# A change to a kernel

A Trainium2 kernel in raw Bass for eight cores. Each change is traced through the code before it is run; then its result is given, and at the end why.

## The inputs

From the reference program:

~~~python
D_MODEL = 1024
BATCH = 8
SEQ = 2048
DEPTH = 2
DEC_BATCH = 128
DEC_SEQ = 8
PAST_LEN = 16384
SSM_GROUP_CH = 16
SSM_WIDTH = D_MODEL // 2
SSM_GROUPS = SSM_WIDTH // SSM_GROUP_CH
SSM_STATE = 64
DT_MIN = 1e-3
DT_MAX = 1e-1
GMLP_HEADS = 4
GMLP_CHUNK = 128
GMLP_WIDTH = D_MODEL // 4
GMLP_HEAD_DIM = GMLP_WIDTH // GMLP_HEADS
POOL_WINDOWS = (2, 4, 8, 16)
POOL_GROUPS = len(POOL_WINDOWS)
POOL_WIDTH = D_MODEL // 2
POOL_GROUP_CH = POOL_WIDTH // POOL_GROUPS
POOL_PAST = max(POOL_WINDOWS) - 1
N_BRANCH = 3
IN_COLS = SSM_WIDTH + 2 * GMLP_WIDTH + POOL_WIDTH + N_BRANCH * D_MODEL
D_FF = ((8 * D_MODEL) // 3 + 127) // 128 * 128
FFN_CONV = 3
LN_EPS = 1e-5
ALPHA = (2 * DEPTH) ** 0.25
BETA = (8 * DEPTH) ** -0.25
def setup_inputs(seed: int = 0) -> dict:
    key = jax.random.key(seed)
    ks = iter(jax.random.split(key, 40))
    def nrm(shape, scale=1.0):
        return jax.random.normal(next(ks), shape, jnp.float32) * scale
    L = DEPTH
    G, N, C = SSM_GROUPS, SSM_STATE, SSM_GROUP_CH
    F2 = 2 * D_FF
    return {
        'x_prompt': nrm((BATCH, SEQ, D_MODEL)),
        'x_sample': nrm((DEC_BATCH, DEC_SEQ, D_MODEL)),
        'state_ssm_re': nrm((L, DEC_BATCH, G, N), 0.1),
        'state_ssm_im': nrm((L, DEC_BATCH, G, N), 0.1),
        'state_pool': nrm((L, DEC_BATCH, POOL_PAST, POOL_WIDTH)),
        'state_ffn_conv': nrm((L, DEC_BATCH, FFN_CONV - 1, F2)),
        'w_in': nrm((L, D_MODEL, IN_COLS), D_MODEL ** -0.5),
        'b_gate': nrm((L, N_BRANCH, D_MODEL), 0.01),
        'ssm_a_re': -0.5 + nrm((L, G, N), 0.01),
        'ssm_a_im': math.pi * jnp.arange(N, dtype=jnp.float32) + nrm((L, G, N), 0.01),
        'ssm_log_step': jax.random.uniform(next(ks), (L, G), jnp.float32,
                                           math.log(DT_MIN), math.log(DT_MAX)),
        'ssm_b_re': nrm((L, G, N, C), (2 * C) ** -0.5),
        'ssm_b_im': nrm((L, G, N, C), (2 * C) ** -0.5),
        'ssm_c_re': nrm((L, G, C, N), (2 * N) ** -0.5),
        'ssm_c_im': nrm((L, G, C, N), (2 * N) ** -0.5),
        'ssm_d': nrm((L, G, C)),
        'ssm_w_glu': nrm((L, SSM_WIDTH, SSM_WIDTH), SSM_WIDTH ** -0.5),
        'ssm_b_glu': nrm((L, SSM_WIDTH), 0.01),
        'gmlp_ln_g': 1.0 + nrm((L, GMLP_WIDTH), 0.05),
        'gmlp_ln_b': nrm((L, GMLP_WIDTH), 0.01),
        'gmlp_w_s': nrm((L, GMLP_HEADS, GMLP_CHUNK, GMLP_CHUNK), GMLP_CHUNK ** -0.5),
        'gmlp_b_s': 1.0 + nrm((L, GMLP_HEADS, GMLP_CHUNK), 0.1),
        'pool_w': nrm((L, POOL_GROUPS, POOL_GROUP_CH, POOL_GROUP_CH), POOL_GROUP_CH ** -0.5),
        'pool_scale': 1.0 + nrm((L, POOL_WIDTH), 0.1),
        'w_br_ssm': nrm((L, SSM_WIDTH, D_MODEL), SSM_WIDTH ** -0.5),
        'w_br_gmlp': nrm((L, GMLP_WIDTH, D_MODEL), GMLP_WIDTH ** -0.5),
        'w_br_pool': nrm((L, POOL_WIDTH, D_MODEL), POOL_WIDTH ** -0.5),
        'w_o': nrm((L, D_MODEL, D_MODEL), BETA * D_MODEL ** -0.5),
        'ln1_g': 1.0 + nrm((L, D_MODEL), 0.05),
        'ln1_b': nrm((L, D_MODEL), 0.01),
        'ffn_w_up': nrm((L, D_MODEL, F2), D_MODEL ** -0.5),
        'ffn_conv_w': nrm((L, FFN_CONV, F2), FFN_CONV ** -0.5),
        'ffn_conv_b': nrm((L, F2), 0.01),
        'ffn_w_down': nrm((L, D_FF, D_MODEL), BETA * D_FF ** -0.5),
        'ln2_g': 1.0 + nrm((L, D_MODEL), 0.05),
        'ln2_b': nrm((L, D_MODEL), 0.01),
    }
~~~

## The kernel

This version passes the check below. Parts that the changes do not touch are left out, as marked.

~~~python
import math
from contextlib import ExitStack
import numpy as np
import concourse.bass as bass
import concourse.mybir as mybir
from concourse.bass_utils import run_bass_kernel_spmd
F32 = mybir.dt.float32
BF16 = mybir.dt.bfloat16
I32 = mybir.dt.int32
AF = mybir.ActivationFunctionType
ALU = mybir.AluOpType
L = 2
# ... lines 13 to 21 left out
NPAIR = 22
# ... lines 23 to 25 left out
HT = [[0, 1], [2, 3, 4]]
# ... lines 27 to 32 left out
class Sems:
    def __init__(self, nc, st, points):
        self.nc, self.st, self.points = nc, st, points
        self.sem, self.count, self.passed = {}, {}, {}
# ... lines 37 to 41 left out
    def n(self, name, *point):
        self.count[name] += 1
        self.passed[(name,) + point] = self.count[name]
        return 1
    def n16(self, name, *point):
        self.count[name] += 16
        self.passed[(name,) + point] = self.count[name]
        return 16
    def at(self, name, *point):
        if self.points is None:
            return 1
        return self.points[(name,) + point]
    def now(self, name):
        return self.count[name]
# ... lines 56 to 74 left out
def build_program():
    points = None
    for final in (False, True):
        nc = bass.Bass("TRN2", target_bir_lowering=False)
        st = ExitStack()
        with st:
            S = Sems(nc, st, points)
            _build(nc, st, S)
            points = S.passed
    return nc, dict(n_sems=len(S.sem))
def _build(nc, st, S):
    pe, act, dve, pool, sp = nc.tensor, nc.scalar, nc.vector, nc.gpsimd, nc.sync
    arena = st.enter_context(nc.sbuf_tensor("arena", [128, 212480 // 4], F32))
    psum = st.enter_context(nc.psum_tensor("psa", [128, 8 * 512], F32))
    n, n16, at, now = S.n, S.n16, S.at, S.now
    PE, ACT, DVE, POOL = S['pe_done'], S['act_done'], S['dve_done'], S['pool_done']
# ... lines 91 to 108 left out
    w_dn = din("w_dn", [L, 128, NPAIR, D])
# ... lines 110 to 136 left out
    hcar = base.alloc([128, 44, 2])
# ... lines 138 to 242 left out
    cpast = blk.alloc([128, 44, 16, 2])
# ... lines 244 to 253 left out
    strips = [blk.alloc([128, 2, 1186]), None]
    cy = [[blk.alloc([128, 512]), blk.alloc([128, 512])], [blk.alloc([128, 512]), None], [None, None]]
    gbuf = Block(arena, Y0, 50688).alloc([128, NPAIR, 1152], BF16)
# ... lines 257 to 260 left out
    strips[1] = blk.alloc([128, 2, 1186])
# ... lines 262 to 271 left out
    def after():
        dve.wait_ge(DVE, now('dve_done'))
    def after_act():
        act.wait_ge(ACT, now('act_done'))
    def vtt(out, a, b, op, *point):
        return dve.tensor_tensor(out, a, b, op).then_inc(DVE, n('dve_done', *point))
# ... lines 278 to 281 left out
        return dve.scalar_tensor_tensor(out, a, s, b, op0, op1).then_inc(DVE, n('dve_done', *point))
    def vcp(out, a, *point):
        return dve.tensor_copy(out, a).then_inc(DVE, n('dve_done', *point))
    def vset(out, v, *point):
        return dve.memset(out, v).then_inc(DVE, n('dve_done', *point))
# ... lines 287 to 321 left out
    def setup():
# ... lines 323 to 325 left out
        vset(ones_bf, 1.0)
        vset(ones_f, 1.0, 'ones')
        pool.wait_ge(DVE, at('dve_done', 'ones'))
        pool.affine_select(tril, ones_f, [[1, 128]], ALU.is_ge, 0.0, base=0,
                           channel_multiplier=-1).then_inc(POOL, n('pool_done', 'tril'))
        pool.wait_ge(POOL, at('pool_done', 'tril'))
        pool.affine_select(identf, tril, [[-1, 128]], ALU.is_ge, 0.0, base=0,
                           channel_multiplier=1).then_inc(POOL, n('pool_done', 'ident'))
        for l in range(L):
            sp.dma_start(out=spm[l], in_=smallp[l]).then_inc(S[f'd_par{l}'], n16(f'd_par{l}'))
        dve.wait_ge(POOL, at('pool_done', 'ident'))
        vcp(identb, identf, 'identb')
        vset(hp, 0.0)
# ... lines 339 to 342 left out
    def build_tables(l):
# ... lines 344 to 352 left out
        def reduce_angle(s0, s1, a, si, *point):
            vts(s0, a, 1.0 / (2 * math.pi), None, ALU.mult, None)
            after()
            vcp(si, s0)
            after()
            vcp(s0, si)
# ... lines 359 to 372 left out
        def b_pool():
            pool.iota(pw[:, 24:32, :].rearrange("p a b -> p (a b)").bitcast(I32), [[1, 128]], base=0,
                      channel_multiplier=0).then_inc(POOL, n('pool_done', 'iota', l))
# ... lines 376 to 395 left out
        def par_dve1():
            dve.wait_ge(POOL, at('pool_done', 'iota', l))
            vcp(iot, pw[:, 24:32, :].rearrange("p a b -> p (a b)").bitcast(I32))
# ... lines 399 to 403 left out
            vset(Wx[:, :, :, 8:15, :], 0.0)
            vset(PAr[:, :, 0:1], 1.0)
            vset(PAi[:, :, 0:1], 0.0)
            vset(PDr[:, :, 8:9], 1.0)
            vset(PDi[:, :, 8:9], 0.0)
# ... lines 409 to 418 left out
        def par_dve2():
# ... lines 420 to 429 left out
            vcp(PDr[:, :, 7], abr)
            vcp(PDi[:, :, 7], abi)
# ... lines 432 to 441 left out
        def par_dve3():
# ... lines 443 to 464 left out
            vcp(a8[l][:, 0], PAr[:, :, 8])
            vcp(a8[l][:, 1], PAi[:, :, 8])
# ... lines 467 to 509 left out
        def mat_pe(h):
# ... lines 511 to 514 left out
            for q in range(4):
# ... lines 516 to 529 left out
                S.passed[('pe_done', 'bTq', l, h, q)] = now('pe_done')
# ... lines 531 to 557 left out
        def turn_dve2(q):
# ... lines 559 to 562 left out
            S.passed[('dve_done', 'tE', l, q)] = now('dve_done')
        class B:
            pass
        B.sp, B.pool, B.par_act1, B.par_act2, B.par_dve = b_sp, b_pool, par_act1, par_act2, par_dve
# ... lines 567 to 570 left out
    def front(l, src, mid):
# ... lines 572 to 574 left out
        key = ('o', l)
# ... lines 576 to 587 left out
        combos = [[(dc, ti) for dc in range(KC) for ti in HT[hf]] for hf in range(2)]
        order3 = (1, 2, 0)
        sid = {}
        for hf in range(2):
# ... lines 592 to 606 left out
        def uc_load(u):
# ... lines 608 to 610 left out
            elif u == 0 and l == 0:
                pool.wait_ge(DVE, at('dve_done', 'tV', l, 1))
            elif u == 0:
                pool.wait_ge(S['d_xo0'], at('d_xo0', 'end', lastkey))
            elif u == 2:
# ... lines 616 to 625 left out
        def prog_pool():
# ... lines 627 to 645 left out
            for m in range(16):
# ... lines 647 to 650 left out
                if m >= 2:
                    dq, hq = (m - 2) % KC, (m - 2) // KC
                    pool.wait_ge(PE, at('pe_done', 'mb', l, sid[(dq, HT[hq][-1], 0)]))
# ... lines 654 to 681 left out
        uorder = [(cc + a, ti) for cc in (0, 2) for ti in HT[0] for a in range(2)]
# ... lines 683 to 686 left out
        def prog_pe():
            def U(hf, cc):
                for ti in HT[hf]:
# ... lines 690 to 703 left out
            def VU(u):
# ... lines 705 to 734 left out
                S.passed[('pe_done', 'V', l, u)] = now('pe_done')
# ... lines 736 to 803 left out
            def merge(dc, ti):
# ... lines 805 to 807 left out
                if ti == HT[hf][0]:
                    pe.wait_ge(S[f'd_wgt{m % 2}'], at(f'd_wgt{m % 2}', l, m))
                    pe.wait_ge(S[f'd_wbt{m % 2}'], at(f'd_wbt{m % 2}', l, m))
                for i in order3:
                    s = sid[(dc, ti, i)]
                    if dc == 0:
                        if i == 1:
                            pe.wait_ge(DVE, at('dve_done', 'yb', l, ti, 1))
                        elif i == 2:
# ... lines 817 to 841 left out
            def wo_step(i, dc):
# ... lines 843 to 846 left out
                if i in (0, 2) and dc == 0:
                    pe.wait_ge(DVE, at('dve_done', 'mgd', l, hf))
# ... lines 849 to 907 left out
            S.passed[('pe_done', 'merged', l)] = now('pe_done')
            wo((2, 3, 4))
            S.passed[('pe_done', 'wo', l)] = now('pe_done')
        def act_U(cc, ti):
# ... lines 912 to 915 left out
            if ti == HT[hf][0]:
                if cc >= 2:
                    act.wait_ge(S[f'd_ud{cc % 2}'], at(f'd_ud{cc % 2}', l, hf * 4 + cc - 2))
                elif hf and cc == 0:
# ... lines 920 to 927 left out
        def prog_act(evac_head):
            def U(hf, cc):
                for ti in HT[hf]:
# ... lines 931 to 1001 left out
            def TH(hf, q):
                w = 2 * NCH[hf]
                table(AF.Gelu_apprx_tanh)
                for oc in range(4):
# ... lines 1006 to 1008 left out
                    elif hf and oc == 0:
# ... lines 1010 to 1012 left out
            def merge(dc, ti):
                c0, w = TILES[ti]
                for i in order3:
# ... lines 1016 to 1019 left out
                    elif s == 0:
# ... lines 1021 to 1112 left out
        def prog_dve():
            def WT():
                dve.wait_ge(S['d_wt'], at('d_wt', l))
                if l == 0:
                    dve.wait_ge(POOL, at('pool_done', 'tril'))
# ... lines 1118 to 1142 left out
            def GB2(t):
# ... lines 1144 to 1150 left out
                elif l:
# ... lines 1152 to 1163 left out
                S.passed[('dve_done', 'n', l, t)] = now('dve_done')
# ... lines 1165 to 1181 left out
            def PL(t, g):
# ... lines 1183 to 1188 left out
                if t == 0:
# ... lines 1190 to 1192 left out
                    vset(x[:, 0:16], 0.0)
                else:
                    if t == 4 and g >= 2:
                        dve.wait_ge(S[f'd_pout{g % 2}'], at(f'd_pout{g % 2}', l, g - 2))
                    vcp(x[:, 0:16], carry[:, g, :])
# ... lines 1198 to 1206 left out
                if t < 4:
                    vcp(carry[:, g, :], x[:, w:w + 16])
# ... lines 1209 to 1222 left out
                S.passed[('dve_done', 'pd', l, t, g)] = now('dve_done')
# ... lines 1224 to 1252 left out
            def SSM_scan(u):
# ... lines 1254 to 1259 left out
                elif l:
                    dve.wait_ge(PE, at('pe_done', 'down', lastkey))
                    dve.wait_ge(S['d_hout'], at('d_hout', l - 1))
                if hf:
                    q1, q2, q3, q4 = [qt[:, i] for i in range(4)]
                    i1, i2 = ini[:, 0], ini[:, 1]
                    vcp(hb[:, :, :, 0], hp[:, :, g0:g0 + 4])
                    vcp(hb[:, :, :, 128:144], h0t[:, :, g0:g0 + 4, :])
# ... lines 1268 to 1274 left out
                else:
                    vset(hb[:, :, :, 0:1], 0.0)
# ... lines 1277 to 1335 left out
            def merge(dc, ti):
                c0, w = TILES[ti]
                hf = 0 if ti < 2 else 1
                for i in order3:
# ... lines 1340 to 1348 left out
                    if i == 0:
                        vstt(mgl[hf][dc][:, c0 - C0[hf]:c0 - C0[hf] + w], mtmp[:, 0:w], 0.5, macc[:, 0:w], ALU.mult, ALU.add,
                             'mgd', l, hf)
# ... lines 1352 to 1453 left out
        def udw(u):
            hf, cc = divmod(u, 4)
            sp.wait_ge(ACT, at('act_done', 'uf', l, cc, HT[hf][-1]))
            sp.dma_start(out=ud[l][hf][cc * 128:(cc + 1) * 128], in_=by_chunk(uf_[hf][cc % 2], hf)).then_inc(
                S[f'd_ud{cc % 2}'], n16(f'd_ud{cc % 2}', l, u))
        def sp_head():
            if l == 0:
                own.sp()
            else:
                sp.wait_ge(DVE, at('dve_done', 'g', lastkey, NPAIR - 1, 4))
# ... lines 1464 to 1472 left out
        def prog_sp():
# ... lines 1474 to 1481 left out
            def yload(hf, q):
# ... lines 1483 to 1486 left out
                elif hf and q < 2:
                    sp.wait_ge(DVE, at('dve_done', 'ya', l, 0, q + 2, 3))
                elif q >= 2 and hf == 0:
# ... lines 1490 to 1493 left out
            def uload(hf, q):
# ... lines 1495 to 1497 left out
                elif hf and q == 0:
                    sp.wait_ge(DVE, at('dve_done', 'zf', l, 0, 3, 3))
                elif hf and q >= 2:
# ... lines 1501 to 1518 left out
            if l:
                sp.wait_ge(S['d_cpo'], at('d_cpo', l - 1))
# ... lines 1521 to 1614 left out
        Front.pool, Front.pe, Front.act, Front.dve, Front.sp = prog_pool, prog_pe, prog_act, prog_dve, prog_sp
# ... lines 1616 to 1619 left out
        sp.dma_start(out=xt[slot][:, :, 0:w], in_=src[:, :, c0:c0 + w]).then_inc(S[f'd_xt{slot}'], n16(f'd_xt{slot}', key, i))
# ... lines 1621 to 1624 left out
        sp.dma_start(out=dst[:, :, c0:c0 + w], in_=xt[slot][:, :, 0:w]).then_inc(S[f'd_xo{slot}'], n16(f'd_xo{slot}', key, i))
# ... lines 1626 to 1631 left out
        dve.wait_ge(PE, at('pe_done', 'prod', key, i, dc))
        vstt(x, x, alpha, bank(where[('prod', key, i, dc)])[:, 0:w], ALU.mult, ALU.add, 'res', key, i, dc)
    def ln_cast(key, i, dc):
        w = TILES[i][1]
        q = len(lnseq)
        lnseq.append((key, i, dc))
        x = xt[slots[key][i]][:, dc, 0:w]
        act.wait_ge(DVE, at('dve_done', 'res', key, i, dc))
        if q >= 3:
            act.wait_ge(PE, at('pe_done', 'sums', *lnseq[q - 3]))
        scp(xbs[q % 3][:, 0:w], x)
        sact(sqs[q % 3][:, 0:w], x, AF.Square, 'cast', key, i, dc)
    sumseq, sumbanks = [], {}
    def ln_sums_pe(key, i, dc):
        w = TILES[i][1]
        q = len(sumseq)
        sumseq.append((key, i, dc))
        pe.wait_ge(ACT, at('act_done', 'cast', key, i, dc))
        if dc == 0:
            sumbanks[key, i] = ((5, 6), (4, 7))[len(sumbanks) % 2]
        b1, b2 = sumbanks[key, i]
        if dc == 0:
            take(b1)
            take(b2)
        pe.matmul(bank(b1)[:, 0:w], ones_bf, xbs[q % 3][:, 0:w], start=dc == 0, stop=dc == KC - 1)
        pe.matmul(bank(b2)[:, 0:w], ones_bf, sqs[q % 3][:, 0:w], start=dc == 0, stop=dc == KC - 1).then_inc(
            PE, n('pe_done', 'sums', key, i, dc))
        if dc == KC - 1:
            users[b1] = [('act_done', 'mean', key, i)]
            users[b2] = [('dve_done', 'var0', key, i)]
    def ln_mean(key, i):
        w = TILES[i][1]
        act.wait_ge(PE, at('pe_done', 'sums', key, i, KC - 1))
        if i:
            act.wait_ge(DVE, at('dve_done', 'nrm', key, i - 1, KC - 1))
        act.mul(mean[:, 0:w], bank(sumbanks[key, i][0])[:, 0:w], 1.0 / D).then_inc(ACT, n('act_done', 'mean', key, i))
        table(AF.Sqrt)
        act.wait_ge(DVE, at('dve_done', 'var', key, i))
        sact(rstd[:, 0:w], rstd[:, 0:w], AF.Sqrt, 'lsq', key, i)
    def ln_var(key, i, eps):
        w = TILES[i][1]
        dve.wait_ge(ACT, at('act_done', 'mean', key, i))
        after()
        vtt(rstd[:, 0:w], mean[:, 0:w], mean[:, 0:w], ALU.mult)
        after()
        vstt(rstd[:, 0:w], bank(sumbanks[key, i][1])[:, 0:w], 1.0 / D, rstd[:, 0:w], ALU.mult, ALU.subtract, 'var0', key, i)
        after()
        vts(rstd[:, 0:w], rstd[:, 0:w], eps, None, ALU.add, None, 'var', key, i)
        dve.wait_ge(ACT, at('act_done', 'lsq', key, i))
        dve.reciprocal(rstd[:, 0:w], rstd[:, 0:w]).then_inc(DVE, n('dve_done'))
    def ln_nrm(key, i, dc):
        w = TILES[i][1]
        x = xt[slots[key][i]][:, dc, 0:w]
        dve.wait_ge(ACT, at('act_done', 'cast', key, i, dc))
        after()
        vtt(x, x, mean[:, 0:w], ALU.subtract)
        after()
        vtt(x, x, rstd[:, 0:w], ALU.mult, 'nrm', key, i, dc)
    def ln_out(key, i, dc, goff, boff, sl, to_xb):
        c0, w = TILES[i]
        x = xt[slots[key][i]][:, dc, 0:w]
        g, b = sl[:, goff + dc:goff + dc + 1], sl[:, boff + dc:boff + dc + 1]
        act.wait_ge(DVE, at('dve_done', 'nrm', key, i, dc))
        if to_xb:
            sact(xb[:, dc, c0:c0 + w], x, AF.Identity, 'xb', key, i, bias=b, scale=g)
            after_act()
        sact(x, x, AF.Identity, 'ln', key, i, dc, bias=b, scale=g)
    def ffn(l, mid, dst):
        sl = spm[l]
        dkey = ('d', l)
        okey = ('o', l)
        slots[dkey] = [0, 1, 1, 0, 1]
        last = l == L - 1
        def last_of(slot):
            return max(i for i in range(5) if slots[okey][i] == slot)
        def chn(pi, j):
            return pi + NPAIR * j
        def samples(s):
            return s[:, 1026:1186].rearrange("p (s t) -> p s t", t=10)
        def samples2(s):
# ... lines 1712 to 1718 stand in the diff
                    g = hf * 44 + q
                    if g < 5:
                        pool.wait_ge(PE, at('pe_done', 'merged', l))
                    else:
# ... lines 1723 to 1728 stand in the diff
                        pool.dma_start(out=wdn0[:, 0], in_=w_dn[l, :, 0]).then_inc(S['d_wdn'], n16('d_wdn'))
                        pool.dma_start(out=wdn1, in_=w_dn[l, :, 1:6]).then_inc(S['d_wdn'], n16('d_wdn'))
                    if hf == 0 and q in (13, 17, 21, 25):
                        if q == 13:
# ... lines 1733 to 1742 stand in the diff
                key = ('f', l, hf)
                for j in range(2):
                    q = 2 * pi + j
                    sl_ = (hf * 44 + q) % 5
                    pe.wait_ge(S[f'd_wup{sl_}'], at(f'd_wup{sl_}', key, q))
                    for ti in HT[hf]:
                        c0, w = TILES[ti]
                        if q == 0:
                            pe.wait_ge(ACT, at('act_done', 'xb', okey, ti))
                        b, ps = ring6(('up', key, pi, j, ti))
                        for k in range(KC):
                            x = pe.matmul(ps[:, 0:w], wup[sl_][:, k, :], xb[:, k, c0:c0 + w], start=k == 0, stop=k == KC - 1)
                        x.then_inc(PE, n('pe_done', 'up', key, pi, j, ti))
                        users[b] = [('act_done', 'hf', key, pi, j, ti)]
            def terms(ps, key, i, dc, k0, k1, off, w):
                for k in range(k0, k1):
                    x = pe.matmul(ps[:, 0:w], wdn(k)[:, dc * 128:(dc + 1) * 128], gbuf[:, k, off:off + w], start=k == 0, stop=k == NPAIR - 1)
                return x
            def down(hf):
                key = ('f', l, hf)
                if hf == 0:
                    pe.wait_ge(S['d_wdn'], at('d_wdn', l))
                steps = [(i, dc) for i in HT[hf] for dc in range(KC)]
                first = HT[hf][0]
                w = TILES[first][1]
                pe.wait_ge(DVE, at('dve_done', 'g', key, 17, first))
                for dc in range(4):
                    b, ps = ring(('prod', dkey, first, dc))
                    terms(ps, dkey, first, dc, 0, 18, 0, w)
                pe.wait_ge(DVE, at('dve_done', 'g', key, NPAIR - 1, first))
                for q, (i, dc) in enumerate(steps):
                    c0, w = TILES[i]
                    if q < 4:
                        b = where[('prod', dkey, i, dc)]
                        x = terms(bank(b), dkey, i, dc, 18, NPAIR, 0, w)
                    else:
                        if dc == 0:
                            pe.wait_ge(DVE, at('dve_done', 'g', key, NPAIR - 1, i))
                        b, ps = ring(('prod', dkey, i, dc))
                        x = terms(ps, dkey, i, dc, 0, NPAIR, c0 - C0[hf], w)
                    x.then_inc(PE, n('pe_done', 'prod', dkey, i, dc))
                    users[b] = [('dve_done', 'res', dkey, i, dc)]
                    if q >= 2:
                        ln_sums_pe(dkey, *steps[q - 2])
                S.passed[('pe_done', 'down', key)] = now('pe_done')
                for q in steps[-2:]:
                    ln_sums_pe(dkey, *q)
            for hf in range(2):
                for pi in range(NPAIR):
                    up(hf, pi)
                down(hf)
            if after_:
                after_.pe_head()
        def pieces(hf):
            return [(j, ti) for j in range(2) for ti in HT[hf]]
        def evac(hf, pi, j, ti):
            key = ('f', l, hf)
            s = strips[pi % 2][:, j]
            off = TILES[ti][0] - C0[hf]
            w = TILES[ti][1]
# ... lines 1803 to 1809 stand in the diff
                scp(s[:, 2 + off:258 + off], ps[:, 0:256])
                scp(samples(s)[:, :, 2:10], ps[:, 256:384].rearrange("p (s t) -> p s t", t=8), 'hf', key, pi, j, ti)
        def evac_head(hf, p):
            if not 0 <= p < len(pieces(hf)):
                return
            if p == 0 and hf == 0:
                act.wait_ge(S['d_xo0'], at('d_xo0', okey, last_of(0)))
            elif p == 0:
                act.wait_ge(S['d_xo0'], at('d_xo0', dkey, 0))
            evac(hf, 0, *pieces(hf)[p])
        def prog_act(after_):
            for hf in range(2):
                key = ('f', l, hf)
                tis = HT[hf]
                nt = len(tis)
                def ident(pi, x):
                    ti = tis[x]
                    off = TILES[ti][0] - C0[hf]
                    ow = TILES[ti][1] if ti < 4 else 416
# ... lines 1829 to 1835 stand in the diff
                        sact(cy[u % 3][j][:, 0:ow], strips[pi % 2][:, j, off:off + ow], AF.Identity, 'id', key, u, j,
                             bias=sl[:, SP_CB + c:SP_CB + c + 1], scale=sl[:, SP_CW + 3 * c:SP_CW + 3 * c + 1])
                def gelu(u):
                    ti = tis[u % nt]
                    ow = TILES[ti][1] if ti < 4 else 416
                    table(AF.Gelu_apprx_tanh)
                    act.wait_ge(DVE, at('dve_done', 'tp', key, u))
                    c = cy[u % 3][1][:, 0:ow]
                    sact(c, c, AF.Gelu_apprx_tanh, 'ge', key, u)
                for pi in range(NPAIR):
                    for x in range(nt):
                        ident(pi, x)
                        if pi + 1 < NPAIR:
                            for j, ti in pieces(hf)[2 * x:2 * x + 2]:
                                evac(hf, pi + 1, j, ti)
                        if pi or x:
                            gelu(pi * nt + x - 1)
                gelu(NPAIR * nt - 1)
                for x, i in enumerate(tis):
                    for dc in range(KC):
                        ln_cast(dkey, i, dc)
                        if x:
                            ln_out(dkey, i - 1, dc, SP_LN2G, SP_LN2B, sl, not last)
                    ln_mean(dkey, i)
                for dc in range(KC):
                    if hf and after_ and dc < 4:
                        after_.act_U(*after_.uorder[2 * dc])
                        after_.act_U(*after_.uorder[2 * dc + 1])
                    ln_out(dkey, tis[-1], dc, SP_LN2G, SP_LN2B, sl, not last)
# ... lines 1865 to 1886 stand in the diff
                    ow = TILES[ti][1] if ti < 4 else 416
                    u = pi * nt + x
                    for tap in (1, 2):
                        for j in range(2):
                            c = chn(pi, j)
                            o = cy[u % 3][j][:, 0:ow]
                            if tap == 1:
                                dve.wait_ge(ACT, at('act_done', 'id', key, u, j))
                            vstt(o, strips[pi % 2][:, j, off + tap:off + tap + ow], sl[:, SP_CW + 3 * c + tap:SP_CW + 3 * c + tap + 1], o,
# ... lines 1896 to 1905 stand in the diff
                    off = TILES[ti][0] - C0[hf]
                    w = TILES[ti][1]
                    v, g = cy[u % 3]
                    dve.wait_ge(ACT, at('act_done', 'ge', key, u))
                    if ti < 4:
                        vtt(gbuf[:, pi, off:off + w], g[:, 0:w], v[:, 0:w], ALU.mult, 'g', key, pi, ti)
                    else:
                        vtt(gbuf[:, pi, off:off + 256], g[:, 0:256], v[:, 0:256], ALU.mult)
                        gs = g[:, 258:418].rearrange("p (s t) -> p s t", t=10)[:, :, 0:8]
                        vs = v[:, 258:418].rearrange("p (s t) -> p s t", t=10)[:, :, 0:8]
                        vtt(gbuf[:, pi, off + 256:off + 384].rearrange("p (s t) -> p s t", t=8), gs, vs, ALU.mult, 'g', key, pi, ti)
                if hf == 0:
                    dve.wait_ge(S['d_xo0'], at('d_xo0', okey, last_of(0)))
# ... lines 1919 to 1934 stand in the diff
                for x, i in enumerate(tis):
                    for dc in range(KC):
                        ln_res(dkey, i, dc, ALPHA)
                        if x:
                            ln_nrm(dkey, i - 1, dc)
                    ln_var(dkey, i, EPS)
                for dc in range(KC):
                    ln_nrm(dkey, tis[-1], dc)
        def prog_sp(after_):
            sp.dma_start(out=cpast, in_=convpast[l]).then_inc(S['d_cp'], n16('d_cp', l))
# ... lines 1945 to 1956 stand in the diff
            ln_store(dkey, 2, dst)
            sp.wait_ge(S['d_xo1'], at('d_xo1', dkey, 2))
            ln_load(dkey, 4, 1, mid)
            ln_store(dkey, 3, dst)
            if after_:
                after_.sp_head()
            if last:
                c0, w = TILES[4]
                for a in (0, 4):
                    sp.wait_ge(ACT, at('act_done', 'ln', dkey, 4, a + 3))
                    sp.dma_start(out=dst[:, a:a + 4, c0:c0 + w], in_=xt[1][:, a:a + 4, 0:w]).then_inc(S['d_xo1'], n16('d_xo1', dkey, 4))
            else:
                ln_store(dkey, 4, dst)
            for i in range(2):
                S.passed[(f'd_xo{i}', 'end', ('f', l, 1))] = now(f'd_xo{i}')
        class Ffn:
            pass
        Ffn.evac_head = evac_head
        Ffn.pool, Ffn.pe, Ffn.act, Ffn.dve, Ffn.sp = prog_pool, prog_pe, prog_act, prog_dve, prog_sp
        return Ffn
    setup()
    fronts = [front(0, xT0, res[0]), front(1, res[1], res[2])]
    ffns = [ffn(0, res[0], res[1]), ffn(1, res[2], yT)]
    heads = [fronts[1], None]
    for l in range(L):
        fronts[l].pool()
        ffns[l].pool()
    for l in range(L):
        fronts[l].pe()
        ffns[l].pe(heads[l])
    for l in range(L):
        fronts[l].act(ffns[l].evac_head)
        ffns[l].act(heads[l])
    for l in range(L):
        fronts[l].dve()
        ffns[l].dve()
    for l in range(L):
        fronts[l].sp()
        ffns[l].sp(heads[l])
    for name in ('d_hout', 'd_vs', 'd_pout0', 'd_pout1', 'd_cpo', 'd_xo0', 'd_xo1', 'd_xo2'):
        sp.wait_ge(S[name], now(name))
_CACHE = {}
def _get_program():
    if 'nc' not in _CACHE:
        _CACHE['nc'], _CACHE['stats'] = build_program()
    return _CACHE['nc']
def _kc(w):
    K, N = w.shape
    return np.ascontiguousarray(w.reshape(K // 128, 128, N).transpose(1, 0, 2))
def _chunkvec(v):
    return np.ascontiguousarray(v.reshape(-1, 128).T)
def _shared_inputs(inp):
    f = np.float32
    sh = {}
    wi = np.stack([_kc(inp['w_in'][l]) for l in range(L)])
    sh['w_u'] = np.ascontiguousarray(wi[..., 0:O1])
    sh['w_g'] = np.ascontiguousarray(wi[..., O1:O3])
    sh['w_p'] = np.ascontiguousarray(wi[..., O3:O4])
    sh['w_gate'] = np.ascontiguousarray(wi[..., O4:].reshape(L, 128, KC, 3, KC, 128).transpose(0, 1, 4, 2, 3, 5))
    wb = np.stack([_kc(np.concatenate([inp['w_br_ssm'][l], inp['w_br_gmlp'][l], inp['w_br_pool'][l]], 0)) for l in range(L)])
    sh['w_br'] = np.ascontiguousarray(wb.reshape(L, 128, 10, KC, 128).transpose(0, 1, 3, 2, 4))
    sh['w_o'] = np.stack([_kc(inp['w_o'][l]) for l in range(L)])
    sh['w_glu'] = np.stack([_kc(inp['ssm_w_glu'][l]) for l in range(L)])
    wu = np.stack([_kc(inp['ffn_w_up'][l]) for l in range(L)])
    sh['w_up'] = np.ascontiguousarray(wu.reshape(L, 128, KC, 2, NPAIR, 128).transpose(0, 1, 4, 3, 2, 5).reshape(L, 128, 44, KC, 128))
    sh['w_dn'] = np.stack([_kc(inp['ffn_w_down'][l]) for l in range(L)])
    sh['w_pool'] = np.ascontiguousarray(np.transpose(inp['pool_w'], (0, 2, 1, 3)))
    bm = np.zeros((L, 128, 2, 16, 16), f)
    cm = np.zeros((L, 128, 2, 16, 16), f)
    cpd = np.zeros((L, 128, 2, 16, 32), f)
    for ri, (bn, cn) in enumerate((('ssm_b_re', 'ssm_c_re'), ('ssm_b_im', 'ssm_c_im'))):
        for g in range(32):
            gp, g2 = g // 2, g % 2
            rows = slice(64 * g2, 64 * g2 + 64)
            ct = np.transpose(inp[cn][:, g], (0, 2, 1))
            bm[:, rows, ri, gp] = inp[bn][:, g]
            cm[:, rows, ri, gp] = ct
            cpd[:, rows, ri, gp, 16 * g2:16 * g2 + 16] = ct
    sh['bm'] = bm
    sh['cm'] = cm
# ... lines 2037 to 2042 left out
    sp = np.zeros((L, 128, NSP), f)
# ... lines 2044 to 2135 left out
~~~

## The check

Each version is built for the chip and then run in the instruction-level simulator with its race detector on. The run must end, and the outputs must be finite and agree with the reference within bounds. A version can fail by a data race, a semaphore race, a deadlock, NaN or inf, wrong values, a read of memory that it has not written, or a refusal by the build. The simulator fills memory that was never written with NaN and refuses most reads of bytes that still belong to an earlier tile.

## Change 1, to the kernel above

~~~diff
--- before.py
+++ after.py
@@ -1712,7 +1712,49 @@
             return s[:, :, 1026:1186].rearrange("p j (s t) -> p j s t", t=10)
         def both(buf, pi):
             return buf[:, pi:pi + NPAIR + 1:NPAIR]
+        def pool_edges(hf, pi):
+            if pi < 0:
+                return
+            key = ('f', l, hf)
+            ti = HT[hf][-1]
+            s = strips[pi % 2]
+            for j in range(2):
+                pool.wait_ge(ACT, at('act_done', 'hf', key, pi, j, ti))
+            pool.wait_ge(POOL, now('pool_done'))
+            if hf:
+                pool.tensor_copy(both(cpast, pi), samples2(s)[:, :, :, 8:10]).then_inc(POOL, n('pool_done'))
+            pool.tensor_copy(both(hcar, pi), s[:, :, 1024:1026]).then_inc(POOL, n('pool_done', 'cv', key, pi))
+            if pi + 1 < NPAIR:
+                pool_halo(hf, pi + 1)
+            elif hf == 0:
+                pool_halo(1, 0)
+        def pool_halo(hf, pi):
+            key = ('f', l, hf)
+            s = strips[pi % 2]
+            if hf == 0 and pi == 0:
+                pool.wait_ge(S['d_xo0'], at('d_xo0', okey, last_of(0)))
+            elif pi == 0:
+                pool.wait_ge(S['d_xo0'], at('d_xo0', dkey, 0))
+                pool.wait_ge(S['d_cp'], at('d_cp', l))
+            if hf == 0 and pi >= 2:
+                S.passed[('pool_done', 'halo', key, pi)] = S.passed[('pool_done', 'halo', key, 1)]
+                return
+            if pi >= 1 and hf:
+                if pi >= 2:
+                    pool.wait_ge(DVE, at('dve_done', 'tp', key, (pi - 1) * len(HT[hf]) - 1))
+                else:
+                    pool.wait_ge(DVE, at('dve_done', 'tp', ('f', l, 0), NPAIR * 2 - 1))
+            elif pi == 1:
+                pool.wait_ge(DVE, at('dve_done', 'mgd', l, 1))
+            if hf == 0:
+                pool.memset(s[:, :, 0:2], 0.0).then_inc(POOL, n('pool_done', 'halo', key, pi))
+                return
+            pool.wait_ge(POOL, now('pool_done'))
+            pool.tensor_copy(s[:, :, 0:2], both(hcar, pi)).then_inc(POOL, n('pool_done'))
+            pool.tensor_copy(samples2(s)[:, :, :, 0:2], both(cpast, pi)).then_inc(POOL, n('pool_done', 'halo', key, pi))
         def prog_pool():
+            if l:
+                pool.wait_ge(S['d_cpo'], at('d_cpo', l - 1))
             for hf in range(2):
                 key = ('f', l, hf)
                 for q in range(44):
@@ -1723,6 +1765,10 @@
                         kq = ('f', l, (g - 5) // 44)
                         pool.wait_ge(PE, at('pe_done', 'up', kq, (g - 5) % 44 // 2, (g - 5) % 2, HT[(g - 5) // 44][-1]))
                     pool.dma_start(out=wup[g % 5], in_=w_up[l, :, q]).then_inc(S[f'd_wup{g % 5}'], n16(f'd_wup{g % 5}', key, q))
+                    if g >= 6 and g % 2 == 0:
+                        if g == 6:
+                            pool_halo(0, 0)
+                        pool_edges((g - 6) // 44, (g - 6) % 44 // 2)
                     if hf == 0 and q == 7:
                         pool.wait_ge(DVE, at('dve_done', 'mgd', l, 1))
                         pool.wait_ge(PE, at('pe_done', 'wo', l))
@@ -1733,10 +1779,13 @@
                             pool.wait_ge(S['d_xo2'], at('d_xo2', okey, last_of(2)))
                         a = q - 13
                         pool.dma_start(out=wdn2[:, a:a + 4], in_=w_dn[l, :, 6 + a:10 + a]).then_inc(S['d_wdn'], n16('d_wdn', l))
+            for pi in (19, 20, 21):
+                pool_edges(1, pi)
             if not last:
                 pool.wait_ge(PE, at('pe_done', 'up', ('f', l, 1), NPAIR - 1, 1, HT[1][-1]))
                 pool.dma_start(out=wu_sb, in_=w_u[l + 1]).then_inc(S['d_wu'], n16('d_wu', l + 1))
                 pool.wait_ge(DVE, at('dve_done', 'g', ('f', l, 1), NPAIR - 1, 4))
+                pool.wait_ge(POOL, at('pool_done', 'cv', ('f', l, 1), NPAIR - 1))
                 pool.dma_start(out=wg_sb, in_=w_g[l + 1]).then_inc(S['d_wg'], n16('d_wg', l + 1))
         def prog_pe(after_):
             def up(hf, pi):
@@ -1803,7 +1852,8 @@
             ps = bank(where[('up', key, pi, j, ti)])
             act.wait_ge(PE, at('pe_done', 'up', key, pi, j, ti))
             if pi >= 2 and ti == HT[hf][0]:
-                act.wait_ge(DVE, at('dve_done', 'cv', key, pi - 2))
+                act.wait_ge(POOL, at('pool_done', 'cv', key, pi - 2))
+                act.wait_ge(DVE, at('dve_done', 'tp', key, (pi - 1) * len(HT[hf]) - 1))
             if ti < 4:
                 scp(s[:, 2 + off:2 + off + w], ps[:, 0:w], 'hf', key, pi, j, ti)
             else:
@@ -1829,7 +1879,7 @@
                     u = pi * nt + x
                     if u >= 3:
                         act.wait_ge(DVE, at('dve_done', 'g', key, (u - 3) // nt, tis[(u - 3) % nt]))
-                    act.wait_ge(DVE, at('dve_done', 'halo', key, pi))
+                    act.wait_ge(POOL, at('pool_done', 'halo', key, pi))
                     for j in range(2):
                         c = chn(pi, j)
                         act.wait_ge(ACT, at('act_done', 'hf', key, pi, j, ti))
@@ -1865,22 +1915,10 @@
                     if hf == 0:
                         evac_head(1, dc - 1)
         def prog_dve():
-            if l:
-                dve.wait_ge(S['d_cpo'], at('d_cpo', l - 1))
             for hf in range(2):
                 key = ('f', l, hf)
                 tis = HT[hf]
                 nt = len(tis)
-                def halo(pi):
-                    if hf == 0:
-                        if pi < 2:
-                            vset(strips[pi][:, :, 0:2], 0.0, 'halo', key, pi)
-                        else:
-                            S.passed[('dve_done', 'halo', key, pi)] = S.passed[('dve_done', 'halo', key, 1)]
-                        return
-                    after()
-                    vcp(strips[pi % 2][:, :, 0:2], both(hcar, pi))
-                    vcp(samples2(strips[pi % 2])[:, :, :, 0:2], both(cpast, pi), 'halo', key, pi)
                 def taps(pi, x):
                     ti = tis[x]
                     off = TILES[ti][0] - C0[hf]
@@ -1896,10 +1934,6 @@
                                  ALU.mult, ALU.add, 'tp', key, u)
                         if tap == 1:
                             after()
-                def carries(pi):
-                    if hf:
-                        vcp(both(cpast, pi), samples2(strips[pi % 2])[:, :, :, 8:10])
-                    vcp(both(hcar, pi), strips[pi % 2][:, :, 1024:1026], 'cv', key, pi)
                 def mult(u):
                     pi, x = u // nt, u % nt
                     ti = tis[x]
@@ -1919,16 +1953,10 @@
                 else:
                     dve.wait_ge(S['d_xo0'], at('d_xo0', dkey, 0))
                     dve.wait_ge(S['d_cp'], at('d_cp', l))
-                halo(0)
                 for pi in range(NPAIR):
-                    if pi + 1 < NPAIR:
-                        halo(pi + 1)
                     for x in range(nt):
                         after()
                         taps(pi, x)
-                        if x == nt - 1:
-                            after()
-                            carries(pi)
                         if pi or x:
                             mult(pi * nt + x - 1)
                 mult(NPAIR * nt - 1)
@@ -1945,12 +1973,14 @@
             sp.wait_ge(S['d_xo1'], at('d_xo1', okey, 4))
             ln_load(dkey, 1, 1, mid)
             sp.wait_ge(DVE, at('dve_done', 'g', ('f', l, 0), NPAIR - 1, 1))
+            sp.wait_ge(POOL, at('pool_done', 'cv', ('f', l, 0), NPAIR - 1))
             ln_load(dkey, 0, 0, mid)
             ln_store(dkey, 0, dst)
             ln_store(dkey, 1, dst)
             sp.wait_ge(S['d_xo1'], at('d_xo1', dkey, 1))
             ln_load(dkey, 2, 1, mid)
             sp.wait_ge(DVE, at('dve_done', 'g', ('f', l, 1), NPAIR - 1, 4))
+            sp.wait_ge(POOL, at('pool_done', 'cv', ('f', l, 1), NPAIR - 1))
             ln_load(dkey, 3, 0, mid)
             sp.dma_start(out=o_conv_p[l], in_=hcar).then_inc(S['d_cpo'], n16('d_cpo'))
             sp.dma_start(out=o_conv_s[l], in_=cpast).then_inc(S['d_cpo'], n16('d_cpo', l))
~~~

### Trace

1. Hunks in order.
   - Adds `pool_edges` (carries: `cpast`, `hcar` from `strips[pi % 2]`) and `pool_halo` (strip columns 0:2 and sample columns 0:2), both on GpSimd with `pool_done`; adds a `d_cpo` wait for layer 1.
   - Calls them inside the `w_up` loop at even g >= 6, with pairs 19, 20, 21 after it, and adds a 'cv' wait before the `wg_sb` load.
   - `evac`: waits on POOL 'cv' and DVE 'tp'.
   - `ident`: waits on POOL 'halo'.
   - DVE: loses `halo`, `carries`, one `after()` and the `d_cpo` wait.
   - SP: two POOL 'cv' waits.

2. Index coverage. At g = 6 the call is `pool_edges(0, 0)`; at g = 48 it is 42 // 2 = pair 21 of half 0; at g = 50 it is (1, 0); at g = 86, 80 gives (1, 18). The tail adds 19, 20, 21, so all 44 pairs occur once.
   Halos: (0,0) comes at g = 6, (0,1) from edges(0,0), (1,0) from edges(0,21), (1,pi) from edges(1,pi-1). For half 0 and pi >= 2 the name 'halo' is copied from pair 1, which is already in `S.passed`. Every name that `ident` and `evac` look up exists in the first build pass.

3. Operands. `both(hcar, pi)` with pi = 21 takes rows 21 and 43 of 44, giving [128,2,2], against `s[:, :, 1024:1026]`, also [128,2,2]. `both(cpast, pi)` is [128,2,16,2], as is `samples2(s)[:, :, :, 8:10]`. All is fp32 in SBUF; the Trainium skill's GPSIMD page names `memset` and `tensor_copy` and forbids only PSUM. No partition is crossed.

4. Does Pool close a cycle by blocking its own weight loads? At g = 6 the load waits for 'up' of g = 1. Then `pool_halo(0,0)` waits for `d_xo0` of the earlier stores, and edges(0,0) waits for pair 0's evacuation by `evac_head`. Those need q = 0 and 1, long loaded.
   Middle trip, half 1: edges(pi-1) stands at q = 2pi+4. It needs 'up' of 2pi-1, evac(pi-1), and, through halo(pi), the taps of pi-2. `ident(pi)` needs that halo, but evac(pi-1) and `ident(pi-2)` precede it on ACT. evac(pi) needs 'cv' of pi-2, at q = 2pi+2, and up(pi), whose loads 2pi and 2pi+1 are earlier on the queue. Each dependence goes back in pairs, so no cycle forms here.

5. Does the new 'tp' wait in `evac` hang ACT? For pair pi it names u0 = (pi-1)*nt-1, the last unit of pi-2. ACT reaches it after `ident(pi-1, 0)` and before `gelu(u0)`. DVE reaches taps(u0) after mult(u0-2), which needs gelu(u0-2), issued at ACT step u0-1. The needed ident(u0) is earlier too. With nt = 2, pi = 2: u0 = 1, no earlier mult is needed. It closes.

6. The turn between halves. At g = 48 edges(0,21) increments 'cv', then halo(1,0) blocks on `at('d_xo0', dkey, 0)`. That store needs `ln_load(dkey, 0, 0, mid)`, which waits for the same 'cv', already incremented before the block. `down(0)` needs `wdn`, loaded by q = 25. g = 44 to 48 are queued already, so `up(1, 2)` waits only for q = 5, after the block. No part of the store depends on that.

7. Strip hazards.
   - evac(pi) overwrites strip pi-2, read by ident, taps and Pool. 'cv' orders Pool; 'tp' orders the taps, which had waited for 'id'.
   - halo(1,pi), pi >= 2, waits for tp index (pi-1)*3-1, the last of pair pi-2. For pi = 1 the index is 22*2-1 = 43, pair 21 of half 0, the last user of strip 1.
   - evac(1,1) has no 'cv' wait. Could it overtake Pool's read in edges(0,21)? ACT runs `ident(0, 0)` of half 1 first, which waits for halo(1,0), issued after that read and after `pool.wait_ge(POOL, now('pool_done'))`. Ordered.
   - Strip 0 for half 1: `evac_head` waits for `d_xo0`, whose store follows SP's 'cv' wait.
   - Halo columns 0:2 of each sample block and evacuation columns 2:10 are disjoint.

8. Strip 1 in half 0. The removed DVE memset came after DVE's whole front; Pool's does not inherit that. `elif pi == 1` waits for 'mgd', DVE's last merge result, and edges(0,0) before it has waited for 'hf' of pair 0, hence for PE 'up', which follows 'wo' on PE. What remains on DVE is layer norm on `xt`, `mean` and `rstd`. The lines placing strip 1's block are left out; the printed waits name the merge buffers among the block's other users. No printed line shows an overlap with the norm buffers.

9. `hcar` and `cpast`. halo(1,pi) reads them before edges(1,pi) writes them, and each starts with a wait on all earlier Pool increments. The Trainium skill's GPSIMD page says consecutive Pool instructions are no barrier between cores; no partition is crossed here, and each dependent pair has the wait. `cpast` is loaded before the first read, through `d_cp` in halo(1,0).
   SP stores both after 'cv' of (1,21). Layer 1's first `hcar` write follows `pool.wait_ge(S['d_cpo'], ...)`; DVE no longer touches either buffer, so its lost wait is not needed.

10. What formerly relied on DVE 'g' to cover the carries? The `wg_sb` load got its own 'cv' wait. SP's later loads and `sp_head` stand behind SP's 'cv' wait. ACT's `act_U` runs after tile 4's casts, which need a load issued after that wait; the same chain covers DVE's next front. The `wu_sb` load has no such wait, but it also waits for no taps or 'g', so in the passing kernel it could not lie over strips still being read.

11. Removed `after()` on DVE. Each `taps` still begins with one, so mult(u-1) sees taps(u-1) complete. The final mult has no new `after()` in front. It waits for 'ge' of that unit, and `gelu` waited for 'tp' of that unit, the last tap. The Trainium skill's VectorE page warns that same-engine read-after-write needs a semaphore; this chain is one. Taps read halo columns through 'id', which followed POOL 'halo'.

12. Values. Half 0 zeros strip columns 0:2 once per strip and no later write in that half reaches them. Half 1 takes them from `hcar` written in half 0. The carries copy the same columns as before, and `pool_edges` waits for both j at the last tile.

13. Weighing. No cycle, unordered pair or unwritten read was found. The riskiest new access is the Pool memset of strip 1 in half 0, closed by the 'mgd' wait with the PE chain of step 8, subject to left-out placement lines. The forecast is a pass.

Verdict before the run: it passes the check (chance of passing: 86 in 100).

### Result

The version passed the check.

## Why change 1 passed

A near version failed with a data race:

~~~text
RaceCondition: Single-core race (core 0)
WRITE(arena) without proper synchronization with prior op READ(arena) which is Pool instruction #191, but this WRITE is only synchronized with Pool instructions through #188. The current op is SDMA packets on HWDGE queue of SP (qSPDynamicHW) engines 0,1,2,3,4,5,6,7,8,9,10,11,12,13,14,15 (#130 on engine 0).
Prior Instruction I-377 :  PL TensorCopy out=[dt.float32@arena_set+9592:[[53120, 128], [44, 2], [1, 2]]] in=[dt.float32@arena_set+44960:[[53120, 128], [1186, 2], [1, 2]]]  update:S[pool_done]++1
[cut]
~~~

From that version to this one:

~~~diff
--- before.py
+++ after.py
@@ -1721,4 +1721,5 @@
             for j in range(2):
                 pool.wait_ge(ACT, at('act_done', 'hf', key, pi, j, ti))
+            pool.wait_ge(POOL, now('pool_done'))
             if hf:
                 pool.tensor_copy(both(cpast, pi), samples2(s)[:, :, :, 8:10]).then_inc(POOL, n('pool_done'))
@@ -1785,4 +1786,5 @@
                 pool.dma_start(out=wu_sb, in_=w_u[l + 1]).then_inc(S['d_wu'], n16('d_wu', l + 1))
                 pool.wait_ge(DVE, at('dve_done', 'g', ('f', l, 1), NPAIR - 1, 4))
+                pool.wait_ge(POOL, at('pool_done', 'cv', ('f', l, 1), NPAIR - 1))
                 pool.dma_start(out=wg_sb, in_=w_g[l + 1]).then_inc(S['d_wg'], n16('d_wg', l + 1))
         def prog_pe(after_):
@@ -1972,4 +1974,5 @@
             ln_load(dkey, 1, 1, mid)
             sp.wait_ge(DVE, at('dve_done', 'g', ('f', l, 0), NPAIR - 1, 1))
+            sp.wait_ge(POOL, at('pool_done', 'cv', ('f', l, 0), NPAIR - 1))
             ln_load(dkey, 0, 0, mid)
             ln_store(dkey, 0, dst)
@@ -1978,4 +1981,5 @@
             ln_load(dkey, 2, 1, mid)
             sp.wait_ge(DVE, at('dve_done', 'g', ('f', l, 1), NPAIR - 1, 4))
+            sp.wait_ge(POOL, at('pool_done', 'cv', ('f', l, 1), NPAIR - 1))
             ln_load(dkey, 3, 0, mid)
             sp.dma_start(out=o_conv_p[l], in_=hcar).then_inc(S['d_cpo'], n16('d_cpo'))
~~~

The easiest place to break is the carry read moved to Pool: SP later loads residual tiles over a strip Pool may still be reading. DVE's 'g' covered that read while `carries` ran on DVE, which did `carries(pi)` before its last `mult`. On Pool, 'g' of pair 21 no longer implies it: in half 0, `evac` of pair 21 waits only for 'cv' of pair 19.

The near version's message shows this. Its read has the shape of `both(hcar, pi)` from `s[:, :, 1024:1026]`; its write is SDMA on SP's queue, ordered only through Pool #188, against read #191. In half 0 pair 19's copy, two `w_up` DMAs (g = 45, 46) and pair 20's copy give exactly 188 to 191, so the pair is likely pair 20's carry against `ln_load(dkey, 0, 0, mid)`, strip 0 being even. The message names neither.

`sp.wait_ge(POOL, at('pool_done', 'cv', ('f', l, 0), NPAIR - 1))` keeps this right, since pair 21's increment follows pair 20's and is preceded by `pool.wait_ge(POOL, now('pool_done'))`. The rule, from the message and code: a DMA overwriting a buffer that another engine reads needs a wait that reaches that engine's last read.

The trace in hindsight. The forecast was right. Step 10 decided it: it asked what DVE 'g' had covered and named SP's 'cv' wait; step 7 used the same wait for strip 0 in half 1. The final step ranked the strip 1 memset as riskiest, whereas the near run broke at the carry read under SP's load. Step 8 rested on left-out placement lines, and step 10's `wu_sb` remark on inference from the passing kernel; the pass settles both for the checker, not for a chip.

To carry over. When a read moves to another engine, list each later overwrite of that buffer which relied on the old engine's count, and give it a wait reaching the new engine's last read.
